# A change to a kernel

A Trainium2 kernel in Tile for eight cores. Each change is traced through the code before it is run; then its result is given, and at the end why.

## The inputs

From the reference program:

~~~python
D_MODEL = 2048
BATCH = 1
SEQ = 512
DEPTH = 2
CHUNK = 64
EPS = 1e-6
NEG = -1e30
CONV_K = 4
HD_A = 128
W_A = D_MODEL // 2
H_A = W_A // HD_A
LOOKBACK = 8
BAND = (LOOKBACK + 1) * CHUNK
REL_MAX = 256
H_B = 4
W_B = D_MODEL // 2
HD_B = W_B // H_B
FORGET_BIAS = 3.0
W_C = D_MODEL // 2
N_BLK_C = 8
BLK_C = W_C // N_BLK_C
C_RG = 8.0
HD_D = 128
W_D = D_MODEL // 2
H_D = W_D // HD_D
EV_SIZES = (W_A, W_A, W_A, W_A, W_B, W_B, W_B, W_B, W_B, 2 * H_B)
OD_SIZES = (W_C, W_C, W_D, W_D, W_D, W_D, H_D, H_D)
EV_IN = sum(EV_SIZES)
OD_IN = sum(OD_SIZES)
W_EV = W_A + W_B
W_OD = W_C + W_D
N_EVEN = (DEPTH + 1) // 2
N_ODD = DEPTH // 2
kernel_name = "hybrid_chunkattn_mlstm_rglru_gdn"
~~~

The reference program's inputs, by name, type and shape, before any split over the cores:

~~~text
x: bfloat16 [1, 512, 2048]
ev_norm: bfloat16 [1, 2048]
ev_w_in: bfloat16 [1, 2048, 9224]
ev_if_bias: bfloat16 [1, 8]
ev_qn_gain: bfloat16 [1, 128]
ev_kn_gain: bfloat16 [1, 128]
ev_rel_bias: bfloat16 [1, 8, 513]
ev_w_out: bfloat16 [1, 2048, 2048]
od_norm: bfloat16 [1, 2048]
od_w_in: bfloat16 [1, 2048, 6160]
od_conv_c_w: bfloat16 [1, 4, 1024]
od_conv_c_b: bfloat16 [1, 1024]
od_gate_w: bfloat16 [1, 8, 128, 256]
od_gate_b: bfloat16 [1, 2048]
od_lambda: bfloat16 [1, 1024]
od_conv_d_w: bfloat16 [1, 4, 3072]
od_a_log: bfloat16 [1, 8]
od_dt_bias: bfloat16 [1, 8]
od_onorm: bfloat16 [1, 128]
od_w_out: bfloat16 [1, 2048, 2048]
~~~

## The kernel

This version passes the check below. Parts that the changes do not touch are left out, as marked.

~~~python
import math
import ml_dtypes
import numpy as np
import concourse.bass as bass
from concourse import mybir
F32 = mybir.dt.float32
BF = mybir.dt.bfloat16
HF = mybir.dt.float16
ACT = mybir.ActivationFunctionType
OP = mybir.AluOpType
AX = mybir.AxisListType
ALL = ("core_a", "core_b", "hbm")
GROUPS = [list(range(8))]
S = 512
D = 2048
EPS = 1e-6
NEG = -1e30
BLOCKS = [(0, 256), (256, 256)]
def input_shard_spec():
    return {
        "ev_rel_bias": (None, ALL, None),
        "ev_w_out": (None, None, ALL),
# ... lines 23 to 31 left out
def _tables():
# ... lines 33 to 44 left out
    strip[(c >= 448) & (q < 64)] = NEG
    tabs.append(strip)
    for l in range(7):
        b = 1 << l
        m = (s // (2 * b) == t // (2 * b)) & (s % (2 * b) < b) & (t % (2 * b) >= b)
        tabs.append(m)
    b = 1
    tabs.append((s // 2 == t // 2) & (t % 2 < 1) & (s % 2 >= 1))
    full = np.concatenate([np.asarray(x, np.float32) for x in tabs], axis=1)
    return full.astype(ml_dtypes.bfloat16)
def kernel(tc, ins, outs):
    nc = tc.nc
    V, A, G, T = nc.vector, nc.scalar, nc.gpsimd, nc.tensor
# ... lines 58 to 62 left out
    with contextlib.ExitStack() as es:
        P = es.enter_context(tc.tile_pool(name="pers", bufs=1))
        l1 = contextlib.ExitStack()
        PJ = es.enter_context(tc.tile_pool(name="pj", bufs=2, space=bass.MemoryType.PSUM))
        PSL = [l1.enter_context(tc.tile_pool(name="pa1", bufs=3, space=bass.MemoryType.PSUM)),
               l1.enter_context(tc.tile_pool(name="pb1", bufs=3, space=bass.MemoryType.PSUM))]
        cur = {"P": l1.enter_context(tc.tile_pool(name="l1p", bufs=1)), "W": l1.enter_context(tc.tile_pool(name="l1w", bufs=2))}
        shared = {"w2f": "xt", "wo2": "wqb", "w2z": "wq"}
        layer1 = {"zrow", "qln", "wka", "wkb", "wv", "wza", "wob", "wzb", "xT", "qhT", "khT", "va", "vb", "kbT", "qbT", "sza", "szb", "Mbc",
                  "strip", "dgx0", "dgx1", "dgx2", "dgx3", "xs", "vecs", "gcols", "gcol", "att0", "att1", "mls0", "mls1"}
        single = {"junk", "junk2", "rel_row", "relq", "rqT"}
        def pers(name, shape, dt=BF):
            pool = cur["P"] if name in layer1 else P
            return pool.tile(shape, dt, name=name, tag=shared.get(name, name))
        def wk(tag, shape, dt=BF, bufs=None):
            return cur["W"].tile(shape, dt, name=tag, tag=tag, bufs=1 if tag in single else bufs)
        def pj():
            return PJ.tile([128, 512], F32, name="pjt", tag="pjt")
        def pa(dt=F32):
            return PSL[0].tile([128, 512 if dt == F32 else 1024], dt, name="pat", tag="pat")
        def pb(dt=F32):
            return PSL[1].tile([128, 512 if dt == F32 else 1024], dt, name="pbt", tag="pbt")
# ... lines 85 to 87 left out
        def const_col(name, val, n=1):
            t = pers(name, [128, n], F32)
            V.memset(t[:], val)
            return t
        c_eps = const_col("c_eps", EPS)
        c_lnq = const_col("c_lnq", -0.5 * math.log(128.0))
        c_one = const_col("c_one", 1.0)
        zrow = pers("zrow", [128, S], F32)
# ... lines 96 to 101 left out
        NV = 25
# ... lines 103 to 106 left out
        rel_d = nc.dram_tensor("rel_scratch", [1, 768], BF)
# ... lines 108 to 136 left out
        def wload(eng, pid, dst, src, c0, n):
            for h in range(4):
                eng.dma_start(out=dst[:, 4 * h:4 * h + 4, :], in_=src[0, 512 * h:512 * h + 512, bass.ds(c0, n)].rearrange("(k p) c -> p k c", p=128))
# ... lines 140 to 162 left out
        nc.sync.dma_start(out=wo1[:], in_=ins["ev_w_out"][0].rearrange("(k p) c -> p k c", p=128))
        w2f = pers("w2f", [128, 16, 5, 128])
        w2z = pers("w2z", [128, 16, 144])
        wload(nc.sync, sp, w2f[:, :, 0, :], w2, sp * 128, 128)
        nc.sync.dma_start(out=tabs[:, 1280:ntab], in_=tabs_d[:, 1280:ntab])
        nc.sync.dma_start(out=w2z[:, :, 128:144], in_=w2[0, :, 6144:6160].rearrange("(k p) c -> p k c", p=128))
        wload(nc.sync, sp, w2z[:, :, 0:128], w2, sp * 128 + 5120, 128)
        for j, c0 in ((2, 3072), (1, 2048), (3, 4096), (4, 1024)):
            wload(nc.sync, sp, w2f[:, :, j, :], w2, sp * 128 + c0, 128)
        gw = pers("gw", [128, 256])
        nc.sync.dma_start(out=gw[:], in_=ins["od_gate_w"][0, 0])
# ... lines 174 to 177 left out
        J = tabs[:, 384:512]
# ... lines 179 to 192 left out
        vc = pers("vc", [128, NV], F32)
        def col(j):
            return vc[:, j - 16:j - 15]
        def rsqrt_cols(name, ss, n, inv):
            r = wk(name, [128, 4], F32)
            A.activation(r[:, 0:n], ss, ACT.Ln, scale=inv, bias=c_eps[:])
            A.activation(r[:, 0:n], r[:, 0:n], ACT.Exp, scale=-0.5)
            return r
        def bcast_cols(dst_psum, cols, n):
            for i in range(n):
                dg = wk("dgf", [128, 128], F32)
                V.tensor_scalar(dg[:], identf[:], cols[:, i:i + 1], None, OP.mult)
                T.matmul(dst_psum[:, i * 128:(i + 1) * 128], lhsT=onesf[:], rhs=dg[:], start=True, stop=True)
# ... lines 206 to 209 left out
        XA = 1088
        for n in range(4):
            junk = wk("junk", [128, XA])
            A.activation(junk[:], xt[:, n, 0:XA], ACT.Square, accum_out=ssx[:, 2 * n:2 * n + 1])
            junk2 = wk("junk2", [128, D - XA])
            V.tensor_tensor_reduce(junk2[:], xt[:, n, XA:D], xt[:, n, XA:D], 1.0, 0.0, OP.mult, OP.add, ssx[:, 2 * n + 1:2 * n + 2])
            V.tensor_tensor(ssa[:, n:n + 1], ssx[:, 2 * n:2 * n + 1], ssx[:, 2 * n + 1:2 * n + 2], OP.add)
            r = rsqrt_cols("rx", ssa[:, n:n + 1], 1, 1.0 / D)
            dg = pers("dgx%d" % n, [128, 128], HF)
            V.tensor_scalar(dg[:], ident, r[:, 0:1], None, OP.mult)
            dgx.append(dg)
        for k in range(16):
            pt = pa() if k % 2 == 0 else pb()
# ... lines 223 to 242 left out
        def sig_ln(z, n, tag, dt=F32, split=True):
            e = wk(tag, [128, n], F32)
            A.activation(e[:], z, ACT.Exp, scale=-1.0)
            A.activation(e[:], e[:], ACT.Ln, bias=c_one[:])
            return e
        def silu_into(dst, z, n, tag):
            e = sig_ln(z, n, tag)
            A.activation(e[:], e[:], ACT.Exp, scale=-1.0)
            V.tensor_tensor(dst, z, e[:], OP.mult)
        def proj(wt, sel, src, t0, nt):
            p = pj()
            for k in range(16):
                T.matmul(p[:, 0:nt], lhsT=sel(wt, k), rhs=src(k), start=(k == 0), stop=(k == 15))
            return p
        qhT = pers("qhT", [128, S], HF)
        qbT = pers("qbT", [128, 2, S])
# ... lines 259 to 261 left out
        mls = [pers("mls%d" % b, [128, BLOCKS[b][1]], F32) for b in range(len(BLOCKS))]
        full = lambda k: xT[:, k, :]
        gqk = pers("gqk", [128, 2], F32)
        G.tensor_scalar(gqk[:, 0:1], qkg[:, 0:1], 128.0 ** -0.5, None, OP.mult)
        G.tensor_copy(gqk[:, 1:2], qkg[:, 1:2])
        def qk_norm(wt, dst, gain):
            p = proj(wt, lambda w, k: w[:, k, :], full, 0, S)
            sq = wk("qsq", [128, S])
            A.activation(sq[:], p[:], ACT.Square)
            p2 = pb()
            T.matmul(p2[:], lhsT=ones, rhs=sq[:], start=True, stop=True)
            lg = wk("qln", [128, S], F32)
            A.activation(lg[:], p2[:], ACT.Ln, scale=1.0 / 128, bias=c_eps[:])
            A.activation(lg[:], lg[:], ACT.Exp, scale=-0.5)
            V.scalar_tensor_tensor(dst, p[:], gain, lg[:], OP.mult, OP.mult)
# ... lines 277 to 285 left out
        for ti in range(4):
# ... lines 287 to 291 left out
            hs = wk("hs", [128, 2, 4], F32)
            V.tensor_tensor(hs[:], p[:, 256:264].rearrange("p (a h) -> p a h", a=2), scb[:, 0:8].rearrange("p (a h) -> p a h", a=2), OP.add)
            V.tensor_tensor(hs[:], hs[:], scb[:, 10:14].unsqueeze(1).to_broadcast([128, 2, 4]), OP.mult)
            V.tensor_reduce(gc[:, :, ti], hs[:], AX.X, OP.add)
        V.tensor_copy(Uf[:], tabs[:, 256:384])
        li, lp = gc[:, 0, :], gc[:, 1, :]
# ... lines 298 to 300 left out
        A.activation(ab[:, 2, :], ab[:, 1, :], ACT.Ln, bias=c_one[:])
        V.scalar_tensor_tensor(lfc[:], lp, 0.0, ab[:, 2, :], OP.min, OP.subtract)
        pF = pb()
        for ti in range(4):
# ... lines 305 to 307 left out
        V.tensor_copy(fcol[:], pF[:, 0:4])
        V.tensor_tensor(acol[:], li, fcol[:], OP.subtract)
        pac = pb()
        bcast_cols(pac, acol, 4)
        V.tensor_tensor_scan(Mbc[:], pac[:], zrow[:], 0.0, OP.max, OP.add)
        Md = wk("Md", [128, S], F32, bufs=1)
        for i in range(4):
            G.tensor_tensor(Md[:, i * 128:(i + 1) * 128], Mbc[:, i * 128:(i + 1) * 128], m_incl, OP.subtract)
        pM = pb()
        mcol = pers("mcol", [128, 4], F32)
        for i in range(4):
            T.matmul(pM[:, i:i + 1], lhsT=Mbc[0:1, i * 128:(i + 1) * 128], rhs=onesf[0:1, 0:1], start=True, stop=True)
        V.tensor_tensor(mcol[:], pM[:, 0:4], fcol[:], OP.add)
        A.activation(mcol[:], mcol[:], ACT.Exp, scale=-1.0)
        def attention(ti):
# ... lines 323 to 327 left out
            mx = wk("mx", [128, 3], F32)
            V.tensor_reduce(mx[:, 0:1], psx[:, 0:nk], AX.X, OP.max, negate=True)
            pe = wk("pe", [128, 512], HF)
            A.activation(pe[:, 0:nk], psx[:, 0:nk], ACT.Exp, bias=mx[:, 0:1], accum_out=mx[:, 1:2])
# ... lines 332 to 343 left out
        def mlstm(b):
            t0, nt = BLOCKS[b]
            nq = nt // 128
            i0 = t0 // 128
            PTs = []
            for j in range(i0 + nq):
                tb = max(0, j * 128 - t0)
                n = nt - tb
                pS = pb()
                for c in range(2):
                    T.matmul(pS[:, 0:n], lhsT=kbT[:, c, j * 128:(j + 1) * 128], rhs=qbT[:, c, t0 + tb:t0 + nt], start=(c == 0), stop=(c == 1))
                Wt = wk("Wt", [128, nt], F32)
                if j >= i0:
                    A.activation(Wt[:, 0:128], Md[:, t0 + tb:t0 + tb + 128], ACT.Exp, scale=-1.0, bias=acol[:, j:j + 1])
                    if n > 128:
                        A.activation(Wt[:, 128:n], Mbc[:, t0 + tb + 128:t0 + nt], ACT.Exp, scale=-1.0, bias=acol[:, j:j + 1])
                else:
                    A.activation(Wt[:, 0:n], Mbc[:, t0 + tb:t0 + nt], ACT.Exp, scale=-1.0, bias=acol[:, j:j + 1])
                PT = wk("PT", [128, nt], bufs=4)
                V.scalar_tensor_tensor(PT[:, 0:n], pS[:, 0:n], 1.0 / 16, Wt[:, 0:n], OP.mult, OP.mult)
                PTs.append((tb, PT))
            phT = pb()
            for i in range(nq):
# ... lines 367 to 381 left out
        def gates1(b):
            t0, nt = BLOCKS[b]
            src = lambda k: xT[:, k, t0:t0 + nt]
            def zpre(wt, tag):
                p = proj(wt, lambda w, k: w[:, k, :], src, t0, nt)
                z = wk(tag, [128, nt], F32)
                V.tensor_scalar(z[:], p[:, 0:nt], -44.0, None, OP.max)
                return z
            za = zpre(wza, "z0")
            ea = sig_ln(za[:], nt, "z1")
            A.activation(ea[:], ea[:], ACT.Exp, scale=-1.0)
            V.tensor_tensor(za[:], za[:], att[b][:], OP.mult)
            V.tensor_tensor(ysend[b][:, 0, :], za[:], ea[:], OP.mult)
            ob = zpre(wob, "z2")
            eo = sig_ln(ob[:], nt, "z3")
            zb = zpre(wzb, "z4")
            ez = sig_ln(zb[:], nt, "z5")
            V.tensor_tensor(zb[:], zb[:], mls[b][:], OP.mult)
            V.tensor_tensor(eo[:], eo[:], ez[:], OP.add)
            A.activation(eo[:], eo[:], ACT.Exp, scale=-1.0)
            V.tensor_tensor(ysend[b][:, 1, :], zb[:], eo[:], OP.mult)
        for c in range(2):
            p = proj(wqb, lambda w, k: w[:, k, c * 128:(c + 1) * 128], full, 0, S)
            A.copy(qbT[:, c, :], p[:])
        strip = pers("strip", [128, 512])
# ... lines 407 to 412 left out
        for j in range(4):
            jj = 3 - j
            T.matmul(pst[:, j * 128:(j + 1) * 128], lhsT=rqT[:, jj * 128:(jj + 1) * 128], rhs=J, start=True, stop=True)
        V.tensor_tensor(strip[:], pst[:], stripm, OP.add)
        for ti in range(4):
            attention(ti)
        for c in range(2):
            p = proj(wkb, lambda w, k: w[:, k, c * 128:(c + 1) * 128], full, 0, S)
            V.tensor_copy(kbT[:, c, :], p[:])
        mlstm(0)
        mlstm(1)
        pv = pb(BF)
        T.transpose(pv[:, 0:NV], vecs[:], ident[0:NV, 0:NV])
        V.tensor_copy(vc[:], pv[:, 0:NV])
        lam = col(27)
        sl = pers("sl", [128, 4], F32)
        V.scalar_tensor_tensor(sl[:, 0:1], lam, -1.0, lam, OP.mult, OP.max)
        A.activation(sl[:, 1:2], sl[:, 0:1], ACT.Exp, scale=-1.0)
        A.activation(sl[:, 2:3], sl[:, 1:2], ACT.Ln, bias=c_one[:])
        V.tensor_scalar(sl[:, 3:4], lam, -1.0, 0.0, OP.mult, OP.max)
        u4 = pers("u4", [128, 1], F32)
        n4 = pers("n4", [128, 1], F32)
        V.tensor_tensor(u4[:], sl[:, 2:3], sl[:, 3:4], OP.add)
        V.tensor_scalar(u4[:], u4[:], 8.0, None, OP.mult)
        V.tensor_scalar(n4[:], u4[:], -1.0, None, OP.mult)
        n8 = pers("n8", [128, 1], F32)
        V.tensor_scalar(n8[:], u4[:], -2.0, None, OP.mult)
        dgw = pers("dgw", [128, 16, 128])
        for g in range(4):
            for j in range(4):
                src = 20 + j if g == 0 else 28 + 4 * (g - 1) + j
                V.tensor_scalar(dgw[:, g * 4 + j, :], ident, col(src), None, OP.mult)
        def gather(name, src, free, pool, tag, bufs=1):
            dst = pool.tile([128, 8] + free, src.dtype, name=name, tag=tag, bufs=bufs)
            letters = "abc"[:len(free)]
            pat = "R p " + " ".join(letters) + " -> S p R " + " ".join(letters)
            with tc.collective(replica_groups=GROUPS, shared_outs=[dst[:]], sems=1) as cc:
                (recv,) = cc.sems
                inc = cc.remote_dma_broadcast_einops(dst[:], src, remote_sem=recv, repeat=pat)
                cc.wait_inc(recv, inc, acquire=[dst[:]])
            return dst
        def mid(b, yall):
            t0, nt = BLOCKS[b]
            nq = nt // 128
            i0 = t0 // 128
            xsend = pers("xsend%d" % b, [128, 2, nt])
            sqs = []
            for mt in range(2):
                p = pj()
                for i in range(nq):
                    T.matmul(p[:, i * 128:(i + 1) * 128], lhsT=xs[:, i0 + i, mt * 128:(mt + 1) * 128], rhs=ident, start=(i == 0), stop=False)
                for w in range(2):
                    for r in range(8):
                        T.matmul(p[:, 0:nt], lhsT=wo1[:, w * 8 + r, mt * 128:(mt + 1) * 128], rhs=yall[:, r, w, :], start=False, stop=(w == 1 and r == 7))
                V.tensor_scalar(xsend[:, mt, :], p[:, 0:nt], col(16 + mt), None, OP.mult)
                sq = wk("x1sq", [128, nt])
                A.activation(sq[:], p[:, 0:nt], ACT.Square)
                A.copy(x1T[:, mt, t0:t0 + nt], p[:, 0:nt])
                sqs.append(sq)
            pss = pb()
            for i in range(nq):
                for mt in range(2):
                    T.matmul(pss[:, i:i + 1], lhsT=sqs[mt][:, i * 128:(i + 1) * 128], rhs=ones[:, 0:1], start=(mt == 0), stop=(mt == 1))
            sss = pers("sss%d" % b, [128, nq], F32)
            V.tensor_copy(sss[:], pss[:, 0:nq])
            xall = gather("xall%d" % b, xsend[:], [2, nt], P, "xall%d" % b)
            sall = gather("sall%d" % b, sss[:], [nq], P, "sall%d" % b)
            return xall, sall
        ys = []
        for b in range(2):
            gates1(b)
            ys.append(gather("yall%d" % b, ysend[b][:], [2, BLOCKS[b][1]], P, "yall%d" % b))
        mids = [mid(b, ys[b]) for b in range(2)]
        l1.close()
        cur["W"] = es.enter_context(tc.tile_pool(name="l2w", bufs=1))
        cur["P"] = cur["W"]
        Q = [es.enter_context(tc.tile_pool(name="qa", bufs=3, space=bass.MemoryType.PSUM)),
             es.enter_context(tc.tile_pool(name="qb", bufs=3, space=bass.MemoryType.PSUM))]
        y2g = [pers("y2g%d" % t, [128, 128]) for t in range(4)]
        y2r = [pers("y2r%d" % b, [128, BLOCKS[b][1]]) for b in range(2)]
        class Odd:
            def __init__(self, b, xall, sall):
                self.b, self.xall, self.sall = b, xall, sall
                self.t0, self.nt = BLOCKS[b]
                self.nq = self.nt // 128
                self.i0 = self.t0 // 128
            def wk(self, tag, shape, dt=BF, bufs=None):
                return wk("%s_%d" % (tag, self.b), shape, dt, bufs)
            def ps(self, dt=F32):
                return Q[self.b].tile([128, 256 if dt == F32 else 512], dt, name="q", tag="q")
            def pj(self):
                return pj()
            def silu(self, pc, name):
                nt = self.nt
                z = self.wk("cz", [128, nt], F32, 2)
                V.tensor_scalar(z[:], pc, -44.0, None, OP.max)
                e = self.wk("cze", [128, nt], F32, 2)
                A.activation(e[:], z[:], ACT.Exp, scale=-1.0)
                A.activation(e[:], e[:], ACT.Ln, bias=c_one[:])
                A.activation(e[:], e[:], ACT.Exp, scale=-1.0)
                r = self.wk(name, [128, nt])
                V.tensor_tensor(r[:], z[:], e[:], OP.mult)
                return r
            def project(self, g):
                xall = self.xall
                return proj(w2f, lambda w, k: w[:, k, g, :], lambda k: xall[:, k // 2, k % 2, :], self.t0, self.nt)
            def conv(self, g, pc):
                t0, nt = self.t0, self.nt
                p = self.project(g)
                V.tensor_tensor(hal[:, g, 3 + t0:3 + t0 + nt], p[:, 0:nt], self.R2[:], OP.mult)
                for j in range(4):
                    T.matmul(pc[:, 0:nt], lhsT=dgw[:, g * 4 + j, :], rhs=hal[:, g, t0 + j:t0 + j + nt], start=(j == 0), stop=(j == 3))
                return pc[:, 0:nt]
            def head(self):
                nq, nt, wk, xall = self.nq, self.nt, self.wk, self.xall
                ss2 = wk("ss2", [128, 4], F32)
                V.tensor_reduce(ss2[:, 0:nq], self.sall[:].rearrange("p r q -> p q r"), AX.X, OP.add)
                r2 = rsqrt_cols("r2_%d" % self.b, ss2[:, 0:nq], nq, 1.0 / D)
                prb = self.ps()
                bcast_cols(prb, r2, nq)
                self.R2 = wk("R2", [128, nt], F32)
                A.copy(self.R2[:], prb[:, 0:nt])
                k2 = self.silu(self.conv(2, self.ps()), "k2")
                self.zs = zs = wk("zs", [128, nq, 128])
                self.ac = ac = wk("ac", [128, 8, nq], F32)
                for i in range(nq):
                    p = self.pj()
                    for k in range(16):
                        T.matmul(p[:, 0:144], lhsT=xall[:, k // 2, k % 2, i * 128:(i + 1) * 128], rhs=w2z[:, k, :], start=(k == 0), stop=(k == 15))
                    hs = wk("hs", [128, 2, 8], F32)
                    V.tensor_tensor(hs[:], p[:, 128:144].rearrange("p (a h) -> p a h", a=2), scb[:, 14:22].unsqueeze(1).to_broadcast([128, 2, 8]), OP.mult)
                    V.tensor_reduce(ac[:, 0:2, i], hs[:], AX.X, OP.add)
                    zr = wk("zr%d" % i, [128, 128], F32)
                    V.tensor_scalar(zr[:], p[:, 0:128], r2[:, i:i + 1], -44.0, OP.mult, OP.max)
                    silu_into(zs[:, i, :], zr[:], 128, "zre%d_%d" % (i, self.b))
                V.tensor_tensor(ac[:, 0:2, 0:nq], ac[:, 0:2, 0:nq], r2[:, 0:nq].unsqueeze(1).to_broadcast([128, 2, nq]), OP.mult)
                V.tensor_scalar(ac[:, 0, :], ac[:, 0, :], scb[:, 9:10], None, OP.add)
                apre = ac[:, 0, :]
                V.scalar_tensor_tensor(ac[:, 2, :], apre, -1.0, apre, OP.mult, OP.max)
                V.tensor_scalar(ac[:, 3, :], ac[:, 1, :], -44.0, None, OP.max)
                A.activation(ac[:, 2:4, :], ac[:, 2:4, :], ACT.Exp, scale=-1.0)
                A.activation(ac[:, 2:4, :], ac[:, 2:4, :], ACT.Ln, bias=c_one[:])
                self.beta = beta = wk("beta", [128, 4, nq], F32)
                A.activation(beta[:, 0, :], ac[:, 3, :], ACT.Exp, scale=-1.0)
                V.scalar_tensor_tensor(ac[:, 5, :], apre, 0.0, ac[:, 2, :], OP.max, OP.add)
                V.tensor_scalar(ac[:, 6, :], ac[:, 5, :], nexpal[:], None, OP.mult)
                pd = self.ps()
                T.matmul(pd[:, 0:nq], lhsT=Uf[:], rhs=ac[:, 6, :], start=True, stop=True)
                T.matmul(pd[:, nq:2 * nq], lhsT=onesf[:], rhs=ac[:, 6, :], start=True, stop=True)
                self.dc = dc = wk("dc", [128, 6, nq], F32)
                V.tensor_copy(dc[:, 0:2, :], pd[:, 0:2 * nq].rearrange("p (a q) -> p a q", a=2))
                dec, dl = dc[:, 0, :], dc[:, 1, :]
                V.tensor_scalar(dc[:, 2, :], dec, -1.0, None, OP.mult)
                V.tensor_tensor(dc[:, 3, :], dl, dec, OP.subtract)
                A.activation(dc[:, 3, :], dc[:, 3, :], ACT.Exp)
                A.activation(dc[:, 4, :], dl, ACT.Exp)
                A.activation(dc[:, 5, :], dec, ACT.Exp)
                V.tensor_tensor(beta[:, 2, :], beta[:, 0, :], dc[:, 5, :], OP.mult)
                pdb = self.ps()
                bcast_cols(pdb, dec, nq)
                m1 = wk("m1", [128, nt], F32)
                m2 = wk("m2", [128, nt], F32)
                self.gT = gT = wk("gT", [128, nt])
                self.gm = gm = wk("gm", [128, nt])
                for i in range(nq):
                    cs = slice(i * 128, (i + 1) * 128)
                    V.scalar_tensor_tensor(m2[:, cs], pdb[:, cs], -1.0, m_str, OP.mult, OP.add)
                    A.activation(gm[:, cs], m2[:, cs], ACT.Exp, bias=dc[:, 0, i:i + 1])
                self.E = wk("E", [128, nt])
                A.activation(self.E[:], pdb[:, 0:nt], ACT.Exp)
                for i in range(nq):
                    cs = slice(i * 128, (i + 1) * 128)
                    V.tensor_tensor(m1[:, cs], pdb[:, cs], m_incl, OP.add)
                    A.activation(gT[:, cs], m1[:, cs], ACT.Exp, bias=dc[:, 2, i:i + 1])
                self.kT = self.l2(k2, 0.0, "kT")
                pG = self.ps()
                for i in range(nq):
                    cs = slice(i * 128, (i + 1) * 128)
                    T.matmul(pG[:, cs], lhsT=self.kT[:, cs], rhs=self.kT[:, cs], start=True, stop=True)
                self.Am = wk("Am", [128, nt])
                for i in range(nq):
                    cs = slice(i * 128, (i + 1) * 128)
                    V.scalar_tensor_tensor(self.Am[:, cs], pG[:, cs], beta[:, 0, i:i + 1], gm[:, cs], OP.mult, OP.mult)
                pA = self.ps(BF)
                for i in range(nq):
                    cs = slice(i * 128, (i + 1) * 128)
                    T.transpose(pA[:, cs], self.Am[:, cs], ident)
                self.AT = wk("AT", [128, nt])
                V.tensor_copy(self.AT[:], pA[:, 0:nt])
            def l2(self, src, bias, name):
                nt = self.nt
                sq = self.wk(name + "sq", [128, nt])
                V.tensor_tensor(sq[:], src[:], src[:], OP.mult)
                p2 = self.ps()
                T.matmul(p2[:, 0:nt], lhsT=ones, rhs=sq[:], start=True, stop=True)
                lg = self.wk(name + "ln", [128, nt], F32)
                A.activation(lg[:], p2[:, 0:nt], ACT.Ln, bias=c_eps[:])
                A.activation(lg[:], lg[:], ACT.Exp, scale=-0.5, bias=bias)
                d = self.wk(name, [128, nt])
                V.tensor_tensor(d[:], src[:], lg[:], OP.mult)
                return d
            def inverse(self):
                nq, nt, wk = self.nq, self.nt, self.wk
                Am, AT = self.Am, self.AT
                def rep_(m):
                    return m.unsqueeze(1).to_broadcast([128, nq, 128])
                def v3(t):
                    return t[:].rearrange("p (q c) -> p q c", q=nq)
                Tm = wk("Tm", [128, nt], bufs=2)
                TT = wk("TT", [128, nt], bufs=2)
                t_ = wk("tm0", [128, nt])
                V.tensor_tensor(v3(t_), v3(Am), rep_(lv0), OP.mult)
                V.tensor_tensor(v3(Tm), rep_(ident), v3(t_), OP.subtract)
                t_ = wk("tm1", [128, nt])
                V.tensor_tensor(v3(t_), v3(AT), rep_(lvT[0]), OP.mult)
                V.tensor_tensor(v3(TT), rep_(ident), v3(t_), OP.subtract)
                for l in range(1, 7):
                    B = wk("Bl", [128, nt], bufs=3)
                    V.tensor_tensor(v3(B), v3(AT), rep_(lvT[l]), OP.mult)
                    pY = self.ps()
                    for i in range(nq):
                        cs = slice(i * 128, (i + 1) * 128)
                        T.matmul(pY[:, cs], lhsT=B[:, cs], rhs=Tm[:, cs], start=True, stop=True)
                    Y = wk("Y", [128, nt], bufs=2)
                    A.copy(Y[:], pY[:, 0:nt])
                    p2 = self.ps()
                    if l < 6:
                        p1 = self.ps()
                        for i in range(nq):
                            cs = slice(i * 128, (i + 1) * 128)
                            T.matmul(p1[:, cs], lhsT=TT[:, cs], rhs=Y[:, cs], start=True, stop=True)
                    for i in range(nq):
                        cs = slice(i * 128, (i + 1) * 128)
                        T.matmul(p2[:, cs], lhsT=Y[:, cs], rhs=TT[:, cs], start=True, stop=True)
                    if l < 6:
                        Tn = wk("Tm", [128, nt], bufs=2)
                        V.tensor_tensor(Tn[:], Tm[:], p1[:, 0:nt], OP.subtract)
                        Tm = Tn
                    Tn = wk("TT", [128, nt], bufs=2)
                    V.tensor_tensor(Tn[:], TT[:], p2[:, 0:nt], OP.subtract)
                    TT = Tn
                self.TT = TT
            def rest(self):
                nq, nt, wk = self.nq, self.nt, self.wk
                beta, dc, kT = self.beta, self.dc, self.kT
                v2 = self.silu(self.conv(3, self.ps()), "v2")
                q2 = self.silu(self.conv(1, self.ps()), "q2")
                qT = self.l2(q2, c_lnq[:], "qT")
                self.qd = wk("qd", [128, nt])
                G.tensor_tensor(self.qd[:], qT[:], self.E[:], OP.mult)
                pk = self.ps(BF)
                for i in range(nq):
                    T.transpose(pk[:, i * 128:(i + 1) * 128], kT[:, i * 128:(i + 1) * 128], ident)
                self.kb = kb = wk("kb", [128, nt])
                self.kd = kd = wk("kd", [128, nt])
                for i in range(nq):
                    cs = slice(i * 128, (i + 1) * 128)
                    A.activation(kb[:, cs], pk[:, cs], ACT.Copy, scale=beta[:, 2, i:i + 1])
                    A.activation(kd[:, cs], pk[:, cs], ACT.Copy, scale=dc[:, 3, i:i + 1])
                pv_ = self.ps(BF)
                for i in range(nq):
                    T.transpose(pv_[:, i * 128:(i + 1) * 128], v2[:, i * 128:(i + 1) * 128], ident)
                self.vbt = vbt = wk("vbt", [128, nt])
                for i in range(nq):
                    cs = slice(i * 128, (i + 1) * 128)
                    A.activation(vbt[:, cs], pv_[:, cs], ACT.Copy, scale=beta[:, 0, i:i + 1])
                pH = self.ps()
                for i in range(nq):
                    cs = slice(i * 128, (i + 1) * 128)
                    T.matmul(pH[:, cs], lhsT=kT[:, cs], rhs=qT[:, cs], start=True, stop=True)
                self.QK = wk("QK", [128, nt])
                V.tensor_tensor(self.QK[:], pH[:, 0:nt], self.gT[:], OP.mult)
            def chain(self):
                nq, nt, wk, i0, dc = self.nq, self.nt, self.wk, self.i0, self.dc
                TT, QK, qd, kd = self.TT, self.QK, self.qd, self.kd
                pwT = self.ps()
                for i in range(nq):
                    cs = slice(i * 128, (i + 1) * 128)
                    T.matmul(pwT[:, cs], lhsT=self.kb[:, cs], rhs=TT[:, cs], start=True, stop=True)
                pu = self.ps()
                for i in range(nq):
                    cs = slice(i * 128, (i + 1) * 128)
                    T.matmul(pu[:, cs], lhsT=TT[:, cs], rhs=self.vbt[:, cs], start=True, stop=True)
                wT = wk("wT", [128, nt])
                V.tensor_copy(wT[:], pwT[:, 0:nt])
                u = wk("u", [128, nt], F32)
                A.copy(u[:], pu[:, 0:nt])
                od = wk("od", [128, 4], F32)
                out = []
                for i in range(nq):
                    ti = i0 + i
                    cs = slice(i * 128, (i + 1) * 128)
                    vn = wk("vn", [128, 128], bufs=2)
                    if ti == 0:
                        V.tensor_copy(vn[:], u[:, cs])
                    else:
                        p1 = self.ps()
                        T.matmul(p1[:, 0:128], lhsT=wT[:, cs], rhs=sbf[ti][:], start=True, stop=True)
                        V.tensor_tensor(vn[:], u[:, cs], p1[:, 0:128], OP.subtract)
                    if ti < 3:
                        p2 = self.ps()
                        T.matmul(p2[:, 0:128], lhsT=kd[:, cs], rhs=vn[:], start=True, stop=True)
                        if ti == 0:
                            V.tensor_copy(sbf[1][:], p2[:, 0:128])
                        else:
                            V.scalar_tensor_tensor(sbf[ti + 1][:], sbf[ti][:], dc[:, 4, i:i + 1], p2[:, 0:128], OP.mult, OP.add)
                    po = self.ps()
                    if ti > 0:
                        T.matmul(po[:, 0:128], lhsT=qd[:, cs], rhs=sbf[ti][:], start=True, stop=False)
                    T.matmul(po[:, 0:128], lhsT=QK[:, cs], rhs=vn[:], start=(ti == 0), stop=True)
                    jk = wk("jk", [128, 128], bufs=2)
                    A.activation(jk[:], po[:, 0:128], ACT.Square, accum_out=od[:, i:i + 1])
                    yp = wk("yp", [128, 128], bufs=2)
                    V.tensor_tensor(yp[:], po[:, 0:128], self.zs[:, i, :], OP.mult)
                    ro = rsqrt_cols("ro_%d_%d" % (self.b, i), od[:, i:i + 1], 1, 1.0 / 128)
                    dg = wk("dgo", [128, 128], bufs=2)
                    V.tensor_scalar(dg[:], ident, ro[:, 0:1], None, OP.mult)
                    py = self.ps()
                    T.matmul(py[:, 0:128], lhsT=yp[:], rhs=dg[:], start=True, stop=True)
                    A.activation(y2g[ti][:], py[:, 0:128], ACT.Copy, scale=col(40))
                    out.append(gather("yg%d" % ti, y2g[ti][:], [128], cur["W"], "yg%d" % ti))
                return out
            def rglru(self):
                b, t0, nt, wk = self.b, self.t0, self.nt, self.wk
                pc = self.conv(0, self.pj())
                xc = wk("xc", [128, nt])
                A.activation(xc[:], pc, ACT.Identity, bias=col(24))
                pp = self.pj()
                T.matmul(pp[:, 0:nt], lhsT=gw[:, 0:128], rhs=xc[:], start=True, stop=True)
                T.matmul(pp[:, nt:2 * nt], lhsT=gw[:, 128:256], rhs=xc[:], start=True, stop=True)
                def gate(j, tag):
                    e = wk(tag, [128, nt], F32)
                    V.tensor_scalar(e[:], pp[:, j * nt:(j + 1) * nt], col(25 + j), -44.0, OP.add, OP.max)
                    A.activation(e[:], e[:], ACT.Exp, scale=-1.0)
                    A.activation(e[:], e[:], ACT.Ln, bias=c_one[:])
                    A.activation(e[:], e[:], ACT.Exp, scale=-1.0)
                    return e
                tr = gate(0, "tr")
                ti_ = gate(1, "ti")
                at = wk("at", [128, nt], F32)
                A.activation(at[:], tr[:], ACT.Exp, scale=n4[:])
                wv_ = wk("thu", [128, nt], F32)
                G.tensor_scalar(wv_[:], tr[:], u4[:], 2.0, OP.mult, OP.mult)
                om = wk("om", [128, nt], F32)
                A.activation(om[:], tr[:], ACT.Exp, scale=n8[:])
                V.tensor_scalar(om[:], om[:], -1.0, 1.0, OP.mult, OP.add)
                pl = wk("pl", [128, nt], F32)
                G.tensor_scalar(pl[:], wv_[:], -0.25, 1.0, OP.mult, OP.add)
                G.tensor_tensor(pl[:], pl[:], wv_[:], OP.mult)
                G.tensor_scalar(pl[:], pl[:], -1.0 / 3, 1.0, OP.mult, OP.add)
                G.tensor_tensor(pl[:], pl[:], wv_[:], OP.mult)
                G.tensor_scalar(pl[:], pl[:], -0.5, 1.0, OP.mult, OP.add)
                G.tensor_tensor(pl[:], pl[:], wv_[:], OP.mult)
                mk = wk("mk", [128, nt], mybir.dt.uint8)
                V.tensor_scalar(mk[:], wv_[:], 0.1, None, OP.is_lt)
                V.copy_predicated(om[:], mk[:], pl[:])
                V.tensor_scalar(om[:], om[:], 1e-18, None, OP.max)
                A.activation(om[:], om[:], ACT.Ln)
                A.activation(om[:], om[:], ACT.Exp, scale=0.5)
                ix = wk("ix", [128, nt], F32)
                G.tensor_tensor(ix[:], ti_[:], xc[:], OP.mult)
                V.tensor_tensor(ix[:], ix[:], om[:], OP.mult)
                V.tensor_tensor_scan(hst[:, t0:t0 + nt], at[:], ix[:], 0.0 if b == 0 else hst[:, t0 - 1:t0], OP.mult, OP.add)
                p = self.project(4)
                zc = wk("zc", [128, nt], F32)
                V.tensor_tensor(zc[:], p[:, 0:nt], self.R2[:], OP.mult)
                z2 = self.silu(zc[:], "zc2")
                V.tensor_tensor(y2r[b][:], z2[:], hst[:, t0:t0 + nt], OP.mult)
                return gather("yr%d" % b, y2r[b][:], [nt], cur["W"], "yr%d" % b)
        def final(ti, yr, yg):
            i = ti % 2
            p = pj()
            for mt in range(2):
                T.matmul(p[:, mt * 128:(mt + 1) * 128], lhsT=x1T[:, mt, ti * 128:(ti + 1) * 128], rhs=ident, start=(mt == 0), stop=False)
            for r in range(8):
                T.matmul(p[:, 0:256], lhsT=yr[:, r, i * 128:(i + 1) * 128], rhs=wo2[:, r, :], start=False, stop=False)
            for r in range(8):
                T.matmul(p[:, 0:256], lhsT=yg[:, r, :], rhs=wo2[:, 8 + r, :], start=False, stop=(r == 7))
            osend = wk("osend", [128, 256], BF, 2)
            V.tensor_copy(osend[:], p[:, 0:256])
            oall = gather("oall%d" % ti, osend[:], [256], cur["W"], "oall", 2)
            eng = nc.sync if ti % 2 == 0 else nc.scalar
            eng.dma_start(out=out[0, ti * 128:(ti + 1) * 128, :].rearrange("p (r c) -> p r c", r=8), in_=oall[:])
        ob = [Odd(b, *mids[b]) for b in range(2)]
        ob[0].head()
        ob[0].inverse()
        ob[0].rest()
        ob[1].head()
        ob[1].inverse()
        ob[1].rest()
        yg = ob[0].chain()
        yr = [ob[0].rglru()]
        yg += ob[1].chain()
        yr.append(ob[1].rglru())
        for ti in range(4):
            final(ti, yr[ti // 2], yg[ti])
~~~

## The check

Each version is built for the chip and then run in the instruction-level simulator with its race detector on. The run must end, and the outputs must be finite and agree with the reference within bounds. A version can fail by a data race, a semaphore race, a deadlock, NaN or inf, wrong values, a read of memory that it has not written, or a refusal by the build. The simulator fills memory that was never written with NaN and refuses most reads of bytes that still belong to an earlier tile. Tile gives a tile its slot at its first write; tiles of one tag take their slots in the order in which the code first writes them, while other ready work may be reordered; a deadlock over slots is found when the kernel is built. The race detector takes semaphore waits and drains, with what follows from them, as order. Queue order serves between TensorE's matmuls and transposes, except in the row-tile case below; on another engine it does not order a compute instruction's write after an earlier compute instruction's read, whatever the distance. It also counts as data races, when nothing orders them, two engines on one PSUM bank and 32-partition quadrant, reads included; two matmuls from different row tiles of one tiling mode into one bank and quadrant; and two Pool instructions in which different Q7 cores both read or both write the same 16 partitions, the cores being counted from each operand's start partition. A wait on an engine's compute instruction covers its earlier compute instructions. Most reads of SBUF or PSUM bytes last written under another tensor's name are refused, padding included.

## Change 1, to the kernel above

~~~diff
--- before.py
+++ after.py
@@ -455,7 +455,7 @@
             t0, nt = BLOCKS[b]
             nq = nt // 128
             i0 = t0 // 128
-            xsend = pers("xsend%d" % b, [128, 2, nt])
+            xsend = pers("xsend%d" % b, [128, 2 * nt + 2 * nq])
             sqs = []
             for mt in range(2):
                 p = pj()
@@ -464,7 +464,7 @@
                 for w in range(2):
                     for r in range(8):
                         T.matmul(p[:, 0:nt], lhsT=wo1[:, w * 8 + r, mt * 128:(mt + 1) * 128], rhs=yall[:, r, w, :], start=False, stop=(w == 1 and r == 7))
-                V.tensor_scalar(xsend[:, mt, :], p[:, 0:nt], col(16 + mt), None, OP.mult)
+                V.tensor_scalar(xsend[:, mt * nt:(mt + 1) * nt], p[:, 0:nt], col(16 + mt), None, OP.mult)
                 sq = wk("x1sq", [128, nt])
                 A.activation(sq[:], p[:, 0:nt], ACT.Square)
                 A.copy(x1T[:, mt, t0:t0 + nt], p[:, 0:nt])
@@ -473,11 +473,9 @@
             for i in range(nq):
                 for mt in range(2):
                     T.matmul(pss[:, i:i + 1], lhsT=sqs[mt][:, i * 128:(i + 1) * 128], rhs=ones[:, 0:1], start=(mt == 0), stop=(mt == 1))
-            sss = pers("sss%d" % b, [128, nq], F32)
-            V.tensor_copy(sss[:], pss[:, 0:nq])
-            xall = gather("xall%d" % b, xsend[:], [2, nt], P, "xall%d" % b)
-            sall = gather("sall%d" % b, sss[:], [nq], P, "sall%d" % b)
-            return xall, sall
+            V.tensor_copy(xsend[:, 2 * nt:2 * nt + nq], pss[:, 0:nq])
+            V.tensor_tensor(xsend[:, 2 * nt + nq:], pss[:, 0:nq], xsend[:, 2 * nt:2 * nt + nq], OP.subtract)
+            return gather("xall%d" % b, xsend[:], [2 * nt + 2 * nq], P, "xall%d" % b)
         ys = []
         for b in range(2):
             gates1(b)
@@ -491,8 +489,8 @@
         y2g = [pers("y2g%d" % t, [128, 128]) for t in range(4)]
         y2r = [pers("y2r%d" % b, [128, BLOCKS[b][1]]) for b in range(2)]
         class Odd:
-            def __init__(self, b, xall, sall):
-                self.b, self.xall, self.sall = b, xall, sall
+            def __init__(self, b, xall):
+                self.b, self.xall = b, xall
                 self.t0, self.nt = BLOCKS[b]
                 self.nq = self.nt // 128
                 self.i0 = self.t0 // 128
@@ -514,8 +512,8 @@
                 V.tensor_tensor(r[:], z[:], e[:], OP.mult)
                 return r
             def project(self, g):
-                xall = self.xall
-                return proj(w2f, lambda w, k: w[:, k, g, :], lambda k: xall[:, k // 2, k % 2, :], self.t0, self.nt)
+                xall, nt = self.xall, self.nt
+                return proj(w2f, lambda w, k: w[:, k, g, :], lambda k: xall[:, k // 2, (k % 2) * nt:(k % 2 + 1) * nt], self.t0, nt)
             def conv(self, g, pc):
                 t0, nt = self.t0, self.nt
                 p = self.project(g)
@@ -526,7 +524,7 @@
             def head(self):
                 nq, nt, wk, xall = self.nq, self.nt, self.wk, self.xall
                 ss2 = wk("ss2", [128, 4], F32)
-                V.tensor_reduce(ss2[:, 0:nq], self.sall[:].rearrange("p r q -> p q r"), AX.X, OP.add)
+                V.tensor_reduce(ss2[:, 0:nq], xall[:, :, 2 * nt:].rearrange("p r (a q) -> p q r a", a=2), AX.XY, OP.add)
                 r2 = rsqrt_cols("r2_%d" % self.b, ss2[:, 0:nq], nq, 1.0 / D)
                 prb = self.ps()
                 bcast_cols(prb, r2, nq)
@@ -538,7 +536,7 @@
                 for i in range(nq):
                     p = self.pj()
                     for k in range(16):
-                        T.matmul(p[:, 0:144], lhsT=xall[:, k // 2, k % 2, i * 128:(i + 1) * 128], rhs=w2z[:, k, :], start=(k == 0), stop=(k == 15))
+                        T.matmul(p[:, 0:144], lhsT=xall[:, k // 2, (k % 2) * nt + i * 128:(k % 2) * nt + (i + 1) * 128], rhs=w2z[:, k, :], start=(k == 0), stop=(k == 15))
                     hs = wk("hs", [128, 2, 8], F32)
                     V.tensor_tensor(hs[:], p[:, 128:144].rearrange("p (a h) -> p a h", a=2), scb[:, 14:22].unsqueeze(1).to_broadcast([128, 2, 8]), OP.mult)
                     V.tensor_reduce(ac[:, 0:2, i], hs[:], AX.X, OP.add)
@@ -599,6 +597,10 @@
                     T.transpose(pA[:, cs], self.Am[:, cs], ident)
                 self.AT = wk("AT", [128, nt])
                 V.tensor_copy(self.AT[:], pA[:, 0:nt])
+            def vq(self):
+                self.v2 = self.silu(self.conv(3, self.ps()), "v2")
+                q2 = self.silu(self.conv(1, self.ps()), "q2")
+                self.qT = self.l2(q2, c_lnq[:], "qT")
             def l2(self, src, bias, name):
                 nt = self.nt
                 sq = self.wk(name + "sq", [128, nt])
@@ -655,9 +657,7 @@
             def rest(self):
                 nq, nt, wk = self.nq, self.nt, self.wk
                 beta, dc, kT = self.beta, self.dc, self.kT
-                v2 = self.silu(self.conv(3, self.ps()), "v2")
-                q2 = self.silu(self.conv(1, self.ps()), "q2")
-                qT = self.l2(q2, c_lnq[:], "qT")
+                v2, qT = self.v2, self.qT
                 self.qd = wk("qd", [128, nt])
                 G.tensor_tensor(self.qd[:], qT[:], self.E[:], OP.mult)
                 pk = self.ps(BF)
@@ -752,17 +752,15 @@
                 at = wk("at", [128, nt], F32)
                 A.activation(at[:], tr[:], ACT.Exp, scale=n4[:])
                 wv_ = wk("thu", [128, nt], F32)
-                G.tensor_scalar(wv_[:], tr[:], u4[:], 2.0, OP.mult, OP.mult)
+                V.tensor_scalar(wv_[:], tr[:], u4[:], 2.0, OP.mult, OP.mult)
                 om = wk("om", [128, nt], F32)
                 A.activation(om[:], tr[:], ACT.Exp, scale=n8[:])
                 V.tensor_scalar(om[:], om[:], -1.0, 1.0, OP.mult, OP.add)
                 pl = wk("pl", [128, nt], F32)
-                G.tensor_scalar(pl[:], wv_[:], -0.25, 1.0, OP.mult, OP.add)
-                G.tensor_tensor(pl[:], pl[:], wv_[:], OP.mult)
-                G.tensor_scalar(pl[:], pl[:], -1.0 / 3, 1.0, OP.mult, OP.add)
-                G.tensor_tensor(pl[:], pl[:], wv_[:], OP.mult)
-                G.tensor_scalar(pl[:], pl[:], -0.5, 1.0, OP.mult, OP.add)
-                G.tensor_tensor(pl[:], pl[:], wv_[:], OP.mult)
+                V.tensor_scalar(pl[:], wv_[:], -1.0 / 24, None, OP.mult)
+                V.scalar_tensor_tensor(pl[:], pl[:], 1.0 / 6, wv_[:], OP.add, OP.mult)
+                V.scalar_tensor_tensor(pl[:], pl[:], -0.5, wv_[:], OP.add, OP.mult)
+                V.scalar_tensor_tensor(pl[:], pl[:], 1.0, wv_[:], OP.add, OP.mult)
                 mk = wk("mk", [128, nt], mybir.dt.uint8)
                 V.tensor_scalar(mk[:], wv_[:], 0.1, None, OP.is_lt)
                 V.copy_predicated(om[:], mk[:], pl[:])
@@ -793,16 +791,16 @@
             oall = gather("oall%d" % ti, osend[:], [256], cur["W"], "oall", 2)
             eng = nc.sync if ti % 2 == 0 else nc.scalar
             eng.dma_start(out=out[0, ti * 128:(ti + 1) * 128, :].rearrange("p (r c) -> p r c", r=8), in_=oall[:])
-        ob = [Odd(b, *mids[b]) for b in range(2)]
-        ob[0].head()
-        ob[0].inverse()
-        ob[0].rest()
-        ob[1].head()
-        ob[1].inverse()
-        ob[1].rest()
-        yg = ob[0].chain()
-        yr = [ob[0].rglru()]
-        yg += ob[1].chain()
-        yr.append(ob[1].rglru())
+        ob = [Odd(b, mids[b]) for b in range(2)]
+        for o in ob:
+            o.head()
+            o.vq()
+            o.inverse()
+        for o in ob:
+            o.rest()
+        yg = []
+        for o in ob:
+            yg += o.chain()
+        yr = [o.rglru() for o in ob]
         for ti in range(4):
             final(ti, yr[ti // 2], yg[ti])
~~~

### Trace

1. The diff, in order.
 - `xsend` goes from `[128, 2, nt]` to flat `[128, 2 * nt + 2 * nq]`, BF; the `tensor_scalar` writes columns `mt * nt:(mt + 1) * nt`.
 - `sss`, `sall` and the second gather are removed. Two VectorE writes put a rounded sum and a remainder in the tail of `xsend`; `mid` returns one gather.
 - `Odd.__init__`, `project` and the 144-column matmul index the flat `xall`. `ss2` is reduced from the tail with `AX.XY`.
 - New `vq` takes three lines out of `rest`, leaving `self.v2` and `self.qT`.
 - In `rglru`, `wv_` and the `pl` polynomial move from GpSimd to VectorE in a new form.
 - The driver runs head, vq, inverse per block, then both rests, both chains and both rglrus.

2. Is every byte of `xsend` written before the gather reads `xsend[:]`? With nt = 256 and nq = 2 the width is 516. Trip mt = 0 writes 0:256 and mt = 1 writes 256:512. `xsend[:, 2 * nt:2 * nt + nq]` writes 512:514, and `xsend[:, 2 * nt + nq:]` writes 514:516. There is no gap, and both blocks have the same sizes.

3. Are the two tail instructions legal? The copy reads `pss` in PSUM and writes SBUF. The subtraction has one PSUM input, `pss[:, 0:nq]`, and one SBUF input. The Trainium skill's PSUM page limits a VectorE instruction to one tensor input from PSUM, so this is within it. Starts are at bytes 1024 and 1028, multiples of 2. The subtraction reads what the preceding VectorE instruction wrote; the DRAIN does not make that safe by itself, but both name the same tile and Tile records the read-after-write and puts in its wait. The output columns 514:516 do not overlap the input columns 512:514.

4. Is the sum of squares still accurate? The copy rounds to bf16; the difference is computed in fp32 and then rounded to bf16. The two parts together keep roughly 16 bits of each sum, against 8 for one part. The fp32 `ss2` then feeds `Ln` and `Exp`, where a relative error near 2^-17 is far below that of the bf16 activations. The values stay positive.

5. Does the gather keep its layout? `free` is `[516]`, letters is `"a"`, and the pattern becomes `R p a -> S p R a`, the same form that `y2g` uses with `[128]`. `dst` is `[128, 8, 516]`, BF like its source. Core r's row starts at byte 1032·r. The removed gather takes its own `recv` semaphore and `wait_inc` with it; its only reader, the `ss2` reduction, now reads `xall`, which the surviving `wait_inc` acquires. No reader is left on `sall`.

6. Does the reduction select the right elements? `xall[:, :, 2 * nt:]` is `[128, 8, 4]`. With a = 2, tail column is a·2 + q: a = 0 is the rounded part, a = 1 the remainder. The view `p q r a` has steps 1, 516 and 2 with counts 2, 8 and 2. `AX.XY` folds r and a, 16 values, and leaves `[128, 2]` for `ss2[:, 0:2]`. For q = 0 it takes columns 512 and 514 of each core; for q = 1, 513 and 515. The result is fp32, so accumulation is not written to a narrow dtype.

7. Do the matmul slices match? In `project`, k = 0 reads core 0 columns 0:256, k = 7 reads core 3 columns 256:512, and k = 15 reads core 7 columns 256:512. For the 144-column matmul with i = 1, k = 15: 256 + 128 = 384 to 512. None reaches the tail, and all agree with the old `[k // 2, k % 2, ...]` indexing.

8. Is there still space? At 32-byte padding per partition, `xsend` grows from 1024 to 1056 while `sss` gives back 32; `xall` grows from 8192 to 8256 while `sall` gives back 64. The net change is zero. Keeping `v2` and `qT` longer adds no tag.

9. Does `vq` read anything unset? It needs `self.R2` and `self.xall`, both set before it. `rest` reads `self.v2` and `self.qT` after `vq` for each block. For b = 1, conv reads `hal` columns 256:259 as halo; for g = 3 and 1 these are written by `ob[0].vq()`, and block 0's write covers 3:259. Block 1 writes 259:515, which block 0's reads, ending before 259, do not touch. For g = 0, `ob[0].rglru()` still precedes `ob[1].rglru()`.

10. Can the new order deadlock on slots? `Q[b]` has 3 slots. In `vq` each `q` tile dies at its silu or `lg` read before a later need. In `inverse` a middle trip holds `pY`, `p1`, `p2`; although `p2` is called first, `p1` is first written before it. For its slot the next `pY` waits only on the copy to `Y`. `pjt` has 2 slots: in `conv(0, self.pj())` the project tile is written first, `pc` second; `pp` takes the first after the `hal` write, and `project(4)` the second after `xc`. Tags ending in the block number are separate. `cz` and `cze` have two slots, each freed within its silu. `dgf` is shared, but each write waits on the previous matmul only. The last `TT` stays live until chain with no later `TT` for that block.

11. Are states between blocks kept? `sbf[2]` is written in chain 0 at ti = 1 and read in chain 1 at ti = 2. `hst[:, 255:256]` is written by block 0's scan before block 1's. The gather order changes to yg0–yg3, yr0, yr1, identically on every core, into distinct destinations.

12. Is the polynomial equal? Old: w − w²/2 + w³/6 − w⁴/24. New: −w/24; then w/6 − w²/24; then −w/2 + w²/6 − w³/24; then w − w²/2 + w³/6 − w⁴/24. They agree. The in-place operands coincide element for element, all SBUF inputs start at partition 0, and `u4` is an fp32 `[128, 1]` scalar. Tile orders each VectorE step on `pl`, and the later GpSimd `ix` reads only `ti_` and `xc`.

13. PSUM collisions: bank counts remain 2 + 3 + 3, and any two engines on one tile are serialized by Tile. The new reads of `pss` are on VectorE only, after its matmuls. This closes.

14. No step left a fault. The riskiest access is the strided `AX.XY` read of the tail; it is closed by the two tail writes covering 512:516 and the gather's `acquire=[dst[:]]`. A residual risk is an unseen builder limit on the 1032-byte row or the reduction form. The forecast is that the version passes.

Verdict before the run: it passes the check (chance of passing: 88 in 100).

### Result

The version passed the check.

## Why change 1 passed

A near version produced NaN or inf:

~~~text
concourse.bass_interp.WorkerFailure: Worker process crashed during simulation: 1 (exit code 1), 5 (exit code 1), 7 (exit code 1), 8 (exit code 1)
Worker 1 raised bass_rust.NonfiniteError: xsend0_1067 has 5 nan elements, 0.007570251937984496%
(The other workers' errors are in this exception's `raised`, and on stderr.)
~~~

From that version to this one:

~~~diff
--- before.py
+++ after.py
@@ -474,5 +474,6 @@
                 for mt in range(2):
                     T.matmul(pss[:, i:i + 1], lhsT=sqs[mt][:, i * 128:(i + 1) * 128], rhs=ones[:, 0:1], start=(mt == 0), stop=(mt == 1))
-            V.tensor_copy(xsend[:, 2 * nt:].bitcast(F32), pss[:, 0:nq])
+            V.tensor_copy(xsend[:, 2 * nt:2 * nt + nq], pss[:, 0:nq])
+            V.tensor_tensor(xsend[:, 2 * nt + nq:], pss[:, 0:nq], xsend[:, 2 * nt:2 * nt + nq], OP.subtract)
             return gather("xall%d" % b, xsend[:], [2 * nt + 2 * nq], P, "xall%d" % b)
         ys = []
@@ -524,5 +525,5 @@
                 nq, nt, wk, xall = self.nq, self.nt, self.wk, self.xall
                 ss2 = wk("ss2", [128, 4], F32)
-                V.tensor_reduce(ss2[:, 0:nq], xall[:, :, 2 * nt:].bitcast(F32).rearrange("p r q -> p q r"), AX.X, OP.add)
+                V.tensor_reduce(ss2[:, 0:nq], xall[:, :, 2 * nt:].rearrange("p r (a q) -> p q r a", a=2), AX.XY, OP.add)
                 r2 = rsqrt_cols("r2_%d" % self.b, ss2[:, 0:nq], nq, 1.0 / D)
                 prb = self.ps()
~~~

The risk is the tail of `xsend`, a bfloat16 tensor that now also carries the fp32 sums of squares. This version stores them as values: the `tensor_copy` rounds each sum into columns 512:514, and the `OP.subtract` instruction puts the rounded remainder into 514:516. Every slot is then a bfloat16 number, and the `AX.XY` reduction adds two such numbers from each of eight cores into fp32 `ss2`.

The near version wrote through `xsend[:, 2 * nt:].bitcast(F32)`, so raw fp32 bytes lay under a bfloat16 name. The upper half of a finite fp32 is a finite bfloat16; the lower half holds mantissa bits, and where its eight bfloat16 exponent bits are all ones it reads as NaN or inf.

The message fits: `xsend0_1067 has 5 nan elements, 0.007570251937984496%` is 5 of 128 × 516 = 66048, so elements were counted at bfloat16 width. It names no instruction; likely the gather's read of `xsend[:]` met them. Four workers crashed, consistent with data-dependent bits.

The deciding rule, finite values at the dtype in which the tensor is read, here bfloat16 through `xsend[:]`, comes from the message. In the starting kernel the sums had their own F32 tile, `sss`, and gather. The near version on a chip: not run.

The trace in hindsight. The forecast was right. Steps 2, 4 and 6 decided it: the tail 512:516 is fully written, each sum is kept as a rounded part plus a remainder, and the reduction takes 16 values per output column. The trace did not ask how the tail's bits read as bfloat16; its step 4 settles that indirectly, since both parts are converted as numbers. The doubt left in step 14, "an unseen builder limit on the 1032-byte row or the reduction form", was a guess, and the pass settles it for the build and the simulator. The slot order argued in step 10 also built without a deadlock.

To carry over. When fp32 values are packed into a bfloat16 tile to save a transfer, and the transfer reads the tile at its own dtype, as `xsend[:]` does here, check what every element reads as at that dtype: a bitcast puts mantissa bits where that dtype has its exponent, so some elements can read as NaN or inf, whereas a rounded part plus a remainder stays finite here.
